# A change to a kernel

A Trainium2 kernel in Tile for eight cores. Each change is traced through the code before it is run; then its result is given, and at the end why.

## The inputs

From the reference program:

~~~python
D_MODEL = 2048
BATCH = 1
SEQ = 512
DEPTH = 1
GRID_W = 64
CTX_LEN = 256
EPS = 1e-6
N_MOD = 6
M_HEADS = 4
M_HEAD_DIM = 256
M_WIDTH = M_HEADS * M_HEAD_DIM
M_CHUNK = 64
M_GATES = 4 * M_HEADS
M_COLS = 4 * M_WIDTH + M_GATES
CV_WIDTH = D_MODEL - M_WIDTH
CV_KSIZE = 31
CV_COLS = 2 * CV_WIDTH
D_MIX = M_WIDTH + CV_WIDTH
N_COLS = M_COLS + CV_COLS
PEER_HEADS = 8
PEER_NKEYS = 128
PEER_EXPERTS = PEER_NKEYS * PEER_NKEYS
PEER_QDIM = 256
PEER_HALF = PEER_QDIM // 2
PEER_TOPK = 16
PEER_BLOCK = 128
kernel_name = 'hybrid_mlstm_conformer_peer_dit'
_drawn_inputs = setup_float32
def setup_float32(seed: int = 0) -> dict:
    key = jax.random.key(0)
    ks = jax.random.split(key, 24)
    D = D_MODEL
    def nrm(k, shape, s):
        return jax.random.normal(k, shape, jnp.float32) * s
    gate_base = jnp.concatenate([jnp.zeros((M_HEADS,), jnp.float32), jnp.linspace(3.0, 6.0, M_HEADS, dtype=jnp.float32),
                                 jnp.zeros((M_HEADS,), jnp.float32), jnp.linspace(3.0, 6.0, M_HEADS, dtype=jnp.float32)])
    return {
        'x': nrm(ks[0], (BATCH, SEQ, D), 1.0),
        'c': nrm(ks[1], (BATCH, D), 1.0),
        'ctx': nrm(ks[2], (BATCH, CTX_LEN, D), 1.0),
        'c_ctx': nrm(ks[3], (D,), 1.0),
        'w_mod': nrm(ks[4], (DEPTH, D, N_MOD * D), 0.5 * D ** -0.5),
        'b_mod': nrm(ks[5], (DEPTH, N_MOD * D), 0.02),
        'g_mix': 1.0 + nrm(ks[6], (DEPTH, D), 0.02),
        'g_ffn': 1.0 + nrm(ks[7], (DEPTH, D), 0.02),
        'w_in': nrm(ks[8], (DEPTH, D, N_COLS), D ** -0.5),
        'b_gate': gate_base + nrm(ks[9], (DEPTH, M_GATES), 0.1),
        'g_mhn': 1.0 + nrm(ks[10], (DEPTH, M_WIDTH), 0.02),
        'conv_w': nrm(ks[11], (DEPTH, CV_KSIZE, CV_WIDTH), CV_KSIZE ** -0.5),
        'conv_b': nrm(ks[12], (DEPTH, CV_WIDTH), 0.02),
        'cn_g': 1.0 + nrm(ks[13], (DEPTH, CV_WIDTH), 0.02),
        'cn_b': nrm(ks[14], (DEPTH, CV_WIDTH), 0.02),
        'w_out': nrm(ks[15], (DEPTH, D_MIX, D), D_MIX ** -0.5),
        'w_query': nrm(ks[16], (DEPTH, D, PEER_HEADS * PEER_QDIM), D ** -0.5),
        'sub_keys': nrm(ks[17], (DEPTH, 2, PEER_NKEYS, PEER_HALF), PEER_HALF ** -0.5),
        'u_emb': nrm(ks[18], (DEPTH, PEER_EXPERTS, D), D ** -0.5),
        'v_emb': nrm(ks[19], (DEPTH, PEER_EXPERTS, D), 1.0),
        'g_final': 1.0 + nrm(ks[20], (D,), 0.02),
    }
def setup_float32(seed=0):
    import zlib
    import numpy as np
    out = dict(_drawn_inputs(seed))
    spreads = {}
    factors = {'g_mix': 3.34,
     'g_mhn': 67.899,
     'conv_b': 4.159,
     'cn_g': 56.284,
     'cn_b': 60.404,
     'g_final': 23.435,
     'g_ffn': 11.752}
    for name, (base, spread) in spreads.items():
        noise = np.random.default_rng([zlib.crc32(name.encode()), seed]).standard_normal(out[name].shape)
        drawn = base * np.exp(spread * noise) if base else spread * noise
        out[name] = __import__('jax').numpy.asarray(drawn.astype(out[name].dtype))
    for name, factor in factors.items():
        out[name] = (out[name] * factor).astype(out[name].dtype)
    return out
def setup_inputs():
    return {k: jnp.asarray(v).astype(jnp.bfloat16) for k, v in setup_float32(0).items()}
~~~

## The kernel

This version passes the check below. Parts that the changes do not touch are left out, as marked.

~~~python
import ml_dtypes
import numpy as np
import concourse.bass as bass
import concourse.tile as tile
from concourse import mybir
from concourse.kernels.custom_comms.mesh import (
    tile_mesh_allgather_device,
    tile_mesh_alltoall_device,
    tile_mesh_einops_device,
)
BF = mybir.dt.bfloat16
F32 = mybir.dt.float32
U32 = mybir.dt.uint32
ACT = mybir.ActivationFunctionType
OP = mybir.AluOpType
GROUPS = [list(range(8))]
EPS = 1e-6
BIG = 1e30
POOL = 184 * 1024
ALL8 = ("core_a", "core_b", "hbm")
ET = mybir.EngineType
def input_shard_spec():
    return {
        "w_out": (None, None, ALL8),
        "w_query": (None, None, ALL8),
        "u_emb": (None, ALL8, None),
        "v_emb": (None, ALL8, None),
        "b_gate": (None, None),
    }
def tables():
    ident = np.eye(128, dtype=np.float32)
    iota = np.tile(np.arange(128, dtype=np.float32)[None, :], (128, 1))
    blk = (np.arange(128)[:, None] % 16 == np.arange(128)[None, :] % 16).astype(np.float32)
    s = np.arange(512).reshape(4, 128)
    mask = np.zeros((2, 128, 2, 4, 256), np.float32)
# ... lines 36 to 42 left out
def kernel(tc: tile.TileContext, ins: dict, outs: list) -> None:
    nc = tc.nc
    pid = nc.partition_id()
    head = pid // 2
# ... lines 47 to 49 left out
    t_iota = nc.inline_tensor(iota_np, name="t_iota")
    t_blk = nc.inline_tensor(blk_np, name="t_blk")
# ... lines 52 to 54 left out
    out = outs[0][0]
    def ag(o, i, pat, stream=None, **sizes):
        tile_mesh_allgather_device(tc, o, i, pat, sizes=sizes or None, replica_groups=GROUPS, stream=stream)
    def a2a(o, i, pat, stream=None, **sizes):
        tile_mesh_alltoall_device(tc, o, i, pat, sizes=sizes or None, replica_groups=GROUPS, stream=stream)
    from contextlib import ExitStack
    with ExitStack() as es:
        cp = es.enter_context(tc.sbuf_pool(name="cp", bufs=1))
        pp = es.enter_context(tc.psum_pool(name="pp", bufs=1))
        es.enter_context(tc.manual_schedule(engines={ET.PE, ET.DVE, ET.Activation}))
        dp = es.enter_context(tc.tile_pool(name="dp", bufs=1, space=bass.MemoryType.DRAM))
        size_of = {BF: 2, F32: 4, U32: 4}
        holes = [(0, POOL)]
        placed = {}
        def alloc(n, top=False):
            cand = [h for h in holes if h[1] - h[0] >= n]
            assert cand, (n, holes, sorted((v[0], v[1], k) for k, v in placed.items() if v[1] > 700))
            h = cand[-1] if top else cand[0]
            holes.remove(h)
            off = h[1] - n if top else h[0]
            rest = (h[0], off) if top else (off + n, h[1])
            if rest[1] > rest[0]:
                holes.append(rest)
            holes.sort()
            return off
        def give(off, n):
            holes.append((off, off + n))
            holes.sort()
            out_ = []
            for a, b in holes:
                if out_ and out_[-1][1] == a:
                    out_[-1] = (out_[-1][0], b)
                else:
                    out_.append((a, b))
            holes[:] = out_
        def T(shape, dt, name, bufs=1, top=False, off=None):
            n = int(np.prod(shape[1:])) * size_of[dt]
            n = (n + 31) // 32 * 32
            if name not in placed:
                placed[name] = (alloc(n * bufs, top) if off is None else off, n * bufs, off is None)
            return cp.tile(shape, dt, name=name, tag=name, bufs=bufs, offset=placed[name][0])
        def free(*names):
            for x in names:
                off, n, own = placed.pop(x)
                if own:
                    give(off, n)
        def after(dma, *insts):
            for x in insts:
                tc.add_manual_dep(
                    dma.ins, x.ins.name,
                    mybir.DependencyInfo(mybir.DependencyClass.Sync, mybir.DependencyReason.SCHED_ONLY),
                    reason="keep the queues free for the exchange",
                )
        def mm(shape=(128, 512), name="mm"):
            return pp.tile(list(shape), F32, name=name, tag="mm", bufs=3)
        def sm(shape=(128, 512), name="sm"):
            return pp.tile(list(shape), F32, name=name, tag="sm", bufs=3)
        def tpb(shape, name="tp"):
            return pp.tile(list(shape), BF, name=name, tag="tp", bufs=2)
        rowsC = T([32, 128], BF, "rowsC")
        rowsD = T([20, 128], BF, "rowsD")
        rowsB = T([46, 128], BF, "rowsB")
        def ldrow(t, r0, n, src, eng):
            eng.dma_start(out=t[r0 : r0 + n, :], in_=src.rearrange("(a p) -> a p", p=128))
        def ld256(name, src):
            w = T([128, 16, 256], BF, name)
            return w, nc.sync.dma_start(out=w[:], in_=src)
        def ld128(name, c0):
            w = T([128, 16, 128], BF, name)
            return w, nc.sync.dma_start(out=w[:], in_=w_in[:, :, bass.ds(c0, 128)])
        def mod_cols(j):
            return w_mod[:, :, bass.ds(pid * 256 + j * 2048, 256)]
        identf = T([128, 128], F32, "identf")
# ... lines 128 to 134 left out
        w_sc1, _ = ld256("wm1", mod_cols(1))
        mhalf = T([128, 8], F32, "mhalf")
        ones_f = T([128, 1], F32, "ones_f")
        ones_b = T([128, 1], BF, "ones_b")
        ident = T([128, 128], BF, "ident")
        sil = T([128, 4, 16], BF, "sil")
        colsC = T([128, 32], F32, "colsC")
        colsD = T([128, 20], F32, "colsD")
        cols = T([128, 46], F32, "cols")
        scol = T([128, 16, 2], F32, "scol")
        SH = T([128, 16, 4], BF, "SH")
        ss = T([128, 6, 2], F32, "ss")
        rt = T([128, 6], F32, "rt")
        xh = T([128, 16, 768], BF, "xh")
        xl = T([128, 16, 768], BF, "xl")
        for nm, n in (("wk", 4096), ("wvg", 4224), ("wq", 8192), ("wca", 4096), ("wcb", 4096), ("wo", 8192)):
            placed[nm] = (alloc(n), n, True)
        xt = T([128, 6, 2048], BF, "xt", top=True)
        def ldx(h):
            hc = slice(h * 1024, h * 1024 + 1024)
            r = [nc.sync.dma_start(out=xt[:, 0:2, hc], in_=ins["ctx"][0][:, hc].rearrange("(a p) c -> p a c", p=128))]
            for a in range(2):
                r.append(nc.sync.dma_start(out=xt[:, 2 + 2 * a : 4 + 2 * a, hc], in_=ins["x"][0][a * 256 : a * 256 + 256, hc].rearrange("(a p) c -> p a c", p=128)))
            return r
        ldx(0)
        nc.vector.memset(ones_f[:], 1.0)
        nc.vector.memset(ones_b[:], 1.0)
        nc.gpsimd.memset(mhalf[:], -0.5)
        upad = T([128, 8, 94], BF, "upad")
        nc.gpsimd.memset(upad[:], 0.0)
        C_GFFN, C_GMHN, C_CB, C_CG, C_CBB, C_BM, C_CW = 0, 2, 4, 5, 6, 7, 15
        ldrow(rowsB, 0, 2, ins["g_ffn"][0][bass.ds(pid * 256, 256)], nc.gpsimd)
        ldrow(rowsB, 2, 2, ins["g_mhn"][0][bass.ds(head * 256, 256)], nc.gpsimd)
        ldrow(rowsB, 4, 1, ins["conv_b"][0][bass.ds(pid * 128, 128)], nc.gpsimd)
        ldrow(rowsB, 5, 1, ins["cn_g"][0][bass.ds(pid * 128, 128)], nc.gpsimd)
        ldrow(rowsB, 6, 1, ins["cn_b"][0][bass.ds(pid * 128, 128)], nc.gpsimd)
        for j in range(2, 6):
            ldrow(rowsB, 3 + 2 * j, 2, ins["b_mod"][0][bass.ds(pid * 256 + j * 2048, 256)], nc.gpsimd)
        nc.gpsimd.dma_start(out=rowsB[15:46, :], in_=ins["conv_w"][0][:, bass.ds(pid * 128, 128)])
        nc.vector.tensor_copy(ident[:], identf[:])
        cps_c = tpb([128, 32], "colsC_ps")
        nc.tensor.transpose(cps_c[:], rowsC[:], ident[:32, :32])
        nc.vector.tensor_copy(colsC[:], cps_c[:])
# ... lines 178 to 183 left out
        nc.vector.tensor_sub(sil[:, 2:4, :], silv, sil[:, 0:2, :])
        def mod_own(w, bias, name):
            ps = sm((128, 2, 4), "mod_ps")
            for a in range(2):
                for k in range(16):
                    nc.tensor.matmul(ps[:, a, :], w[:, k, a * 128 : a * 128 + 128], sil[:, :, k], start=(k == 0), stop=(k == 15))
            t = T([128, 2, 2], F32, "modt", bufs=2)
            o = T([128, 2, 2], F32, name)
            nc.vector.tensor_copy(t[:], ps[:, :, 2:4])
            nc.vector.tensor_add(o[:], ps[:, :, 0:2], t[:])
            last[0] = nc.vector.tensor_tensor(o[:], o[:], bias.unsqueeze(2).to_broadcast([128, 2, 2]), op=OP.add)
            return o
        last = [None]
        bgc = T([128, 1], F32, "bgc")
        bgb = T([128, 1], BF, "bgb")
        nc.gpsimd.memset(bgb[:], 0.0)
        GROW = (0, 64, 32, 96)
# ... lines 201 to 204 left out
        selm = T([64, 2, 128], F32, "selm")
        nc.gpsimd.memset(selm[:], 0.0)
        for d in range(2):
            nc.gpsimd.memset(selm[32 * d : 32 * d + 1, d, :], 1.0)
        cps_d = tpb([128, 20], "colsD_ps")
        nc.tensor.transpose(cps_d[:], rowsD[:], ident[:20, :20])
        nc.vector.tensor_copy(colsD[:], cps_d[:])
        m_sc1 = mod_own(w_sc1, colsD[:, 18:20], "m_sc1")
        for d in ldx(1):
            after(d, last[0])
        scall = T([128, 8, 2, 2], F32, "scall")
        ag(scall[:], m_sc1[:], "R p c v -> S p R c v", "a")
        def stat(tt, h, eng):
            hc = slice(h * 1024, h * 1024 + 1024)
            if eng == "a":
                junk = T([128, 1024], BF, "junk", top=True)
                nc.scalar.activation(junk[:], xt[:, tt, hc], ACT.Square, accum_out=ss[:, tt, h : h + 1])
            else:
                junkv = T([128, 1024], BF, "junkv", top=True)
                nc.vector.scalar_tensor_tensor(
                    junkv[:], xt[:, tt, hc], 1.0, xt[:, tt, hc], op0=OP.mult, op1=OP.mult, accum_out=ss[:, tt, h : h + 1]
                )
        for tt in range(6):
            stat(tt, 0, "avaava"[tt])
        gmixb = colsD[:, 0:16].rearrange("p (r a) -> p r a", a=2).unsqueeze(3).to_broadcast([128, 8, 2, 2])
        sc4 = scol[:].rearrange("p (r a) v -> p r a v", a=2)
        nc.vector.tensor_scalar(sc4, scall[:], 1.0, None, op0=OP.add)
# ... lines 232 to 234 left out
        w_sh1, _ = ld256("wm0", mod_cols(0))
# ... lines 236 to 241 left out
        def xpose(k):
            ps = xps[k] = pp.tile([128, 768], BF, name="xps", tag=("tp", "sm")[k % 2], bufs=(2, 3)[k % 2])
            for tt in range(6):
                nc.tensor.transpose(ps[:, tt * 128 : tt * 128 + 128], xt[:, tt, k * 128 : k * 128 + 128], ident[:])
        def xevac(k):
            ps = xps[k]
            for v, sl in ((0, slice(256, 768)), (1, slice(0, 256))):
                nc.scalar.activation(xh[:, k, sl], ps[:, sl], ACT.Copy, scale=scol[:, k, v : v + 1])
            for v, sl in ((0, slice(256, 768)), (1, slice(0, 256))):
                nc.vector.scalar_tensor_tensor(xl[:, k, sl], ps[:, sl], scol[:, k, v : v + 1], xh[:, k, sl], op0=OP.mult, op1=OP.subtract)
# ... lines 252 to 276 left out
        Rbc = T([128, 768], F32, "Rbc")
        Ro = T([128, 256], F32, "Ro")
        Rq = T([128, 256], F32, "Rq")
        def bcast_rows(dst_ps, col):
            nc.tensor.matmul(dst_ps, col.to_broadcast([128, 128]), identf[:], start=True, stop=True)
# ... lines 282 to 291 left out
        wq, d = ld256("wq", w_in[:, :, bass.ds(head * 256, 256)])
        after(d, have_sh)
        wcb, _ = ld128("wcb", pid * 128 + 5136)
        wca, _ = ld128("wca", pid * 128 + 4112)
        free("xt", "junk", "junkv", "wm1", "sg", "silf", "scall")
        KT = T([128, 2, 2, 768], BF, "KT")
        QT = T([128, 2, 2, 256], BF, "QT")
        V = T([128, 6, 256], BF, "V")
        so = T([128, 2, 256], F32, "so")
        acol = T([128, 6, 2], F32, "acol")
        emx = T([128, 2, 2], F32, "emx")
        Mb = T([128, 2, 256], F32, "Mb")
        diag = T([128, 31, 128], BF, "diag")
        mask = T([128, 2, 4, 256], BF, "mask")
        def bias_cols(w, ct, name):
            ps = sm((128, 4), "bps")
            for k in range(16):
                nc.tensor.matmul(ps[:], w[:, k, ct * 128 : ct * 128 + 128], SH[:, k, :], start=(k == 0), stop=(k == 15))
            b = T([128, 2], F32, name)
            tmp = T([128, 2], F32, "btmp", bufs=2)
            nc.vector.tensor_copy(tmp[:], ps[:, 2:4])
            nc.vector.tensor_add(b[:], ps[:, 0:2], tmp[:])
            return b
        def evac_hl(ps, n, R, bias, hi_dst, lo_dst):
            t = T([128, 512], F32, "evt", bufs=3)
            nc.vector.tensor_tensor(t[:, 0:n], ps, R, op=OP.mult)
            nc.scalar.activation(hi_dst, t[:, 0:n], ACT.Identity, bias=bias)
            nc.vector.scalar_tensor_tensor(lo_dst, t[:, 0:n], bias, hi_dst, op0=OP.add, op1=OP.subtract)
# ... lines 320 to 325 left out
        kd = dp.tile([8, 128, 2, 768], BF, name="kd", tag="kd")
# ... lines 327 to 336 left out
        irow = T([64, 768], F32, "irow")
# ... lines 338 to 341 left out
        Mo = T([64, 256], F32, "Mo")
        exo = T([64, 256], F32, "exo")
# ... lines 344 to 381 left out
        for tt in range(6):
            v = 1 if tt < 2 else 0
            nc.vector.scalar_tensor_tensor(Vo[:, tt, :], vps[tt // 3][:, tt % 3, 0:128], rt[:, tt : tt + 1], vb[:, v, :], op0=OP.mult, op1=OP.add)
        vd = dp.tile([8, 128, 6, 128], BF, name="vd", tag="vd")
        ag(vd[:], Vo[:], "R p a e -> S R p a e", "k2")
        for r in range(2):
            dv = nc.sync.dma_start(out=V[:, :, r * 128 : r * 128 + 128], in_=vd[bass.ds(head * 2 + r, 1), :, :, :].rearrange("o p a e -> (o p) a e"))
        wo, _ = ld256("wo", w_in[:, :, bass.ds(head * 256 + 3072, 256)])
        nc.sync.dma_start(out=mask[:], in_=t_mask[bass.ds(half, 1), :, :].rearrange("o p (d j t) -> (o p) d j t", d=2, j=4))
        nc.vector.scalar_tensor_tensor(lf[:], frow[:], 0.0, lf[:], op0=OP.min, op1=OP.subtract)
        def scan(dst, src, o0, o1):
            nc.vector.tensor_tensor_scan(dst[0:1, :], src[0:1, :], src[0:1, :], 0.0, op0=o0, op1=o1)
            a, b = slice(0, 256), slice(256, 768)
            nc.vector.tensor_tensor_scan(
                dst[32:33, a][:, ::-1], src[32:33, a][:, ::-1], src[32:33, a][:, ::-1], 0.0, op0=o0, op1=o1
            )
            nc.vector.tensor_tensor_scan(
                dst[32:33, b][:, ::-1], src[32:33, b][:, ::-1], src[32:33, b][:, ::-1], dst[32:33, 0:1], op0=o0, op1=o1
            )
        scan(Bc, lf, OP.add, OP.bypass)
        own = bass.ds(256 + half * 256, 256)
        qev = []
        for ct in range(2):
# ... lines 405 to 428 left out
            upad[:, :, 15:79], tabs[1][0][:].rearrange("p (a b) -> p a b", a=8), tabs[1][1][:, 0:1],
            tabs[0][0][:].rearrange("p (a b) -> p a b", a=8), op0=OP.add, op1=OP.mult,
        )
        acol_ps = sm((128, 6, 2), "acol_ps")
        for tt in range(6):
            nc.tensor.matmul(acol_ps[:, tt, :], irow[:, tt * 128 : tt * 128 + 128], selm[:, :, 0], start=True, stop=True)
        nc.vector.tensor_copy(acol[:], acol_ps[:])
        ecol_ps = sm((128, 2, 2), "ecol_ps")
        for t2 in range(2):
            nc.tensor.matmul(ecol_ps[:, t2, :], exo[:, t2 * 128 : t2 * 128 + 128], selm[:, :, 0], start=True, stop=True)
        Mb_ps = sm((128, 2, 256), "Mb_ps")
        for d in range(2):
            nc.tensor.matmul(Mb_ps[:, d, :], selm[:, d, :], Mo[:], start=True, stop=True)
        nc.vector.tensor_copy(Mb[:], Mb_ps[:])
        sop = []
        for ct in range(2):
            ob = bias_cols(wo, ct, f"ob{ct}")
            ps = mm()
            for k in range(16):
                nc.tensor.matmul(ps[:, 0:256], wo[:, k, ct * 128 : ct * 128 + 128], xh[:, k, own], start=(k == 0), stop=(k == 15))
            t = T([128, 512], F32, "evt", bufs=3)
            nc.vector.tensor_tensor(t[:, 0:256], ps[:, 0:256], Ro[:], op=OP.mult)
            nc.scalar.activation(so[:, ct, :], t[:, 0:256], ACT.Sigmoid, bias=ob[:, 0:1])
        nc.scalar.activation(emx[:], ecol_ps[:], ACT.Exp, scale=-1.0)
        free("wm0", "m_sh1", "wk", "wvg", "wg", "wgz", "KTo", "Vo", "gt", "frow", "lf", "Bc", "vb")
        free("irow", "Mo", "exo", "selm", "Ro", "Rq", "Rbc", "evt", "xh", "xl", "wq", "wca", "wcb", "wo")
        uT_off = alloc(64 * 1024)
        un_off = alloc(12 * 1024)
        w_late = {}
        for j in (2, 4, 3, 5):
            w_late[j], d = ld256(f"wm{j}", mod_cols(j))
            after(d, dv)
        xo = T([128, 4, 256], BF, "xo")
        nc.sync.dma_start(out=xo[:], in_=ins["x"][0][:, bass.ds(pid * 256, 256)].rearrange("(a p) c -> p a c", p=128))
        skn = T([128, 2, 128], BF, "skn")
        nc.sync.dma_start(out=skn[:], in_=ins["sub_keys"][0].rearrange("q n d -> n q d"))
        u_e = ins["u_emb"][0]
        uts = []
        def fill(n):
            for _ in range(n):
                i = len(uts)
                if i == 16:
                    return
                un = T([128, 2048], BF, "un", bufs=3, off=un_off)
                nc.sync.dma_start(out=un[:], in_=u_e[i * 128 : i * 128 + 128, :])
                uT = T([128, 16, 128], BF, f"uT{i}", off=uT_off + i * 4096)
                for kk in range(2):
                    ps = tpb([128, 8, 128])
                    for k in range(8):
                        nc.tensor.transpose(ps[:, k, :], un[:, (kk * 8 + k) * 128 : (kk * 8 + k + 1) * 128], ident[:])
                    if kk == 0:
                        nc.vector.tensor_copy(uT[:, 0:8, :], ps[:])
                    else:
                        nc.scalar.copy(uT[:, 8:16, :], ps[:])
                uts.append(uT)
        num = [T([128, 2, 256], F32, f"num{d}") for d in range(2)]
        W = T([128, 2, 6, 256], F32, "W")
        Ssb = T([128, 6, 256], F32, "Ssb")
        Pb = T([128, 2, 6, 256], BF, "Pb")
        for st in range(6):
# ... lines 489 to 494 left out
            for d in range(2):
                if st < 2:
                    nc.scalar.activation(W[:, d, st, :], Mb[:, d, :], ACT.Exp, scale=-1.0, bias=acol[:, st, d : d + 1])
                else:
                    nc.vector.scalar_tensor_tensor(
                        W[:, d, st, :], Mb[:, d, :], acol[:, st, d : d + 1], mask[:, d, st - 2, :], op0=OP.subtract, op1=OP.max
                    )
                    nc.scalar.activation(W[:, d, st, :], W[:, d, st, :], ACT.Exp, scale=-1.0)
            nc.scalar.copy(Ssb[:, st, :], ps[:, 0:256])
        cps = mm(name="cps")
        for j in range(31):
            nc.tensor.matmul(cps[:].rearrange("p (a b) -> p a b", a=8), diag[:, j, :], upad[:, :, j : j + 64], start=(j == 0), stop=(j == 30))
        y = T([128, 2, 512], F32, "y")
        cbias = cols[:, C_CB : C_CB + 1]
        den_ps = sm((128, 2, 2), "den_ps")
        for d in range(2):
            for st in range(6):
                nc.vector.tensor_mul(W[:, d, st, :], Ssb[:, st, :], W[:, d, st, :])
                if st % 3 == 0:
                    nc.gpsimd.tensor_copy(Pb[:, d, st, :], W[:, d, st, :])
                else:
                    nc.scalar.copy(Pb[:, d, st, :], W[:, d, st, :])
            if d == 0:
                nc.scalar.activation(y[:, 0, :], cps[:], ACT.Identity, bias=cbias)
                nc.scalar.activation(y[:, 1, :], cps[:], ACT.Square, bias=cbias)
                cst_ps = sm((128, 2, 4), "cst_ps")
                for j in range(2):
                    for tt in range(4):
                        nc.tensor.matmul(cst_ps[:, j, tt : tt + 1], y[:, j, tt * 128 : tt * 128 + 128], ones_f[:, 0:1], start=True, stop=True)
                csto = T([128, 8], F32, "csto")
                nc.vector.tensor_copy(csto[:], cst_ps[:].rearrange("p a b -> p (a b)"))
                csta = T([128, 8, 8], F32, "csta")
                ag(csta[:], csto[:], "R p f -> S p R f", "c")
            for t2 in range(2):
                nps = mm(name="nps")
                for st in range(6):
                    nc.tensor.matmul(den_ps[:, d, t2 : t2 + 1], W[:, d, st, t2 * 128 : t2 * 128 + 128], ones_f[:, 0:1], start=(st == 0), stop=(st == 5))
                for st in range(6):
                    nc.tensor.matmul(nps[:, 0:256], Pb[:, d, st, t2 * 128 : t2 * 128 + 128], V[:, st, :], start=(st == 0), stop=(st == 5))
                nc.scalar.copy(num[d][:, t2, :], nps[:, 0:256])
        dinv = T([128, 2, 2], F32, "dinv")
        nc.scalar.activation(dinv[:], den_ps[:], ACT.Abs)
        nc.vector.tensor_tensor(dinv[:], dinv[:], emx[:].rearrange("p t d -> p d t"), op=OP.max)
        nc.vector.reciprocal(dinv[:], dinv[:])
        hss = T([128, 2], F32, "hss")
        hfs = []
        for t2 in range(2):
            hf = T([128, 256], F32, "hf", bufs=2)
            nc.vector.tensor_scalar(hf[:], num[0][:, t2, :], dinv[:, 0, t2 : t2 + 1], None, op0=OP.mult)
            nc.vector.scalar_tensor_tensor(hf[:], num[1][:, t2, :], dinv[:, 1, t2 : t2 + 1], hf[:], op0=OP.mult, op1=OP.add)
            hj = T([128, 256], BF, "hj", bufs=2)
            nc.scalar.activation(hj[:], hf[:], ACT.Square, accum_out=hss[:, t2 : t2 + 1])
            hfs.append(hf)
        cst = T([128, 8], F32, "cst")
        nc.vector.tensor_reduce(cst[:], csta[:].rearrange("p r f -> p f r"), axis=mybir.AxisListType.X, op=OP.add)
        nc.vector.tensor_scalar(cst[:], cst[:], 1.0 / 1024, None, op0=OP.mult)
        cmu = cst[:, 0:4]
        crs = T([128, 4], F32, "crs")
        nc.vector.tensor_mul(crs[:], cmu, cmu)
        nc.vector.tensor_sub(crs[:], cst[:, 4:8], crs[:])
        nc.vector.tensor_scalar(crs[:], crs[:], 0.0, EPS, op0=OP.max, op1=OP.add)
        nc.vector.tensor_scalar(hss[:], hss[:], 1.0 / 256, EPS, op0=OP.mult, op1=OP.add)
        nc.gpsimd.tensor_tensor(hss[:], hss[:], mhalf[:, 0:2], op=OP.pow)
        nc.gpsimd.tensor_tensor(crs[:], crs[:], mhalf[:, 0:4], op=OP.pow)
        m_ga1 = mod_own(w_late[2], cols[:, C_BM : C_BM + 2], "m_ga1")
        m_sc2 = mod_own(w_late[4], cols[:, C_BM + 4 : C_BM + 6], "m_sc2")
        hT_ps = tpb([128, 2, 256], "hT_ps")
        mT = T([128, 2, 256], BF, "mT")
        for t2 in range(2):
# ... lines 564 to 568 left out
            nc.vector.scalar_tensor_tensor(
                mT[:, et, :], hT_ps[:, et, :], cols[:, C_GMHN + et : C_GMHN + et + 1], so[:, et, :], op0=OP.mult, op1=OP.mult
            )
        free("wm2", "wm4")
        mall = T([128, 8, 2, 256], BF, "mall")
        cvall = T([128, 8, 512], BF, "cvall")
        ag(mall[:], mT[:], "R p e t -> S p R e t", "m")
        cb_ps = [sm((128, 4, 128), "cb_ps") for _ in range(2)]
        for tt in range(4):
            bcast_rows(cb_ps[0][:, tt, :], cst[:, tt : tt + 1])
        for tt in range(4):
# ... lines 580 to 584 left out
        cvT = T([128, 512], BF, "cvT")
        nc.vector.tensor_mul(cvT[:], y[:, 0, :], y[:, 1, :])
        ag(cvall[:], cvT[:], "R p t -> S p R t", "c")
        m_sh2 = mod_own(w_late[3], cols[:, C_BM + 2 : C_BM + 4], "m_sh2")
        m_ga2 = mod_own(w_late[5], cols[:, C_BM + 6 : C_BM + 8], "m_ga2")
        gs2 = T([128, 2], F32, "gs2")
        nc.vector.scalar_tensor_tensor(gs2[:], m_sc2[:, :, 0], 1.0, cols[:, C_GFFN : C_GFFN + 2], op0=OP.add, op1=OP.mult)
        free("wm3", "wm5")
        wout, _ = ld256("wout", ins["w_out"][0].rearrange("(k p) c -> p k c", p=128))
        wq2, _ = ld256("wq2", ins["w_query"][0].rearrange("(k p) c -> p k c", p=128))
        xd = T([128, 2, 512], BF, "xd")
        for ct in range(2):
            ps = tpb([128, 512], "xo_ps")
# ... lines 598 to 603 left out
            nc.tensor.transpose(sk_ps[:, q, :], skn[:, q, :], ident[:])
        nc.vector.tensor_copy(skT[:], sk_ps[:])
        fill(3)
        free("mask", "num0", "num1", "W", "Ssb", "Pb", "dinv", "hss", "hf", "hj", "hn", "mT")
        free("KT", "QT", "V", "so", "upad", "Mb", "diag")
        x1T = T([128, 2, 512], F32, "x1T")
        sq2_ps = sm((128, 2, 4), "sq2_ps")
        for ct in range(2):
# ... lines 612 to 636 left out
        for tt in range(4):
# ... lines 638 to 640 left out
        for ct in range(2):
# ... lines 642 to 644 left out
            nc.scalar.activation(h2o[:], t[:], ACT.Identity, scale=gs2[:, ct : ct + 1], bias=m_sh2[:, ct, 0:1])
            ag(h2[:, ct, :, :], h2o[:], "R p t -> S p R t", f"h{ct}")
        fill(8)
        iota = T([128, 128], BF, "iota")
        nc.gpsimd.dma_start(out=iota[:], in_=t_iota[:, :])
        blk = T([128, 128], F32, "blk")
        nc.gpsimd.dma_start(out=blk[:], in_=t_blk[:, :])
        gfb = T([128, 256], BF, "gfb")
        gsrc = ins["g_final"][:].rearrange("(g f) -> g f", g=8)
        for g in range(8):
            nc.gpsimd.dma_start(out=gfb[g * 16 : g * 16 + 16, :], in_=gsrc[g : g + 1, :].to_broadcast([16, 256]))
        free("xd", "wout", "mall", "cvall")
        gact = T([128, 16, 512], BF, "gact")
        G = [T([128, 8, 16, 16], BF, f"G{tt}") for tt in range(4)]
        def h2k(j):
            return h2[:, j // 8, j % 8, :]
        def kof(j):
            return (j % 8) * 2 + j // 8
# ... lines 663 to 672 left out
        def x1_exchange():
            for tt in range(4):
                ps = sm((128, 256), "x1ps")
                for ct in range(2):
                    nc.tensor.transpose(ps[:, ct * 128 : ct * 128 + 128], x1T[:, ct, tt * 128 : tt * 128 + 128], identf[:])
                nc.scalar.copy(x1t[:, tt, :], ps[:])
            a2a(x1o[:], x1t[:], "R (S t) a f -> S (R t) a f", "c")
            ga_ps = sm((16, 2, 128), "ga_ps")
            for a in range(2):
                nc.tensor.matmul(ga_ps[:, a, :], m_ga2[:, a, 0:1].to_broadcast([128, 16]), identf[:], start=True, stop=True)
            nc.scalar.copy(gao[:], ga_ps[:].rearrange("p a b -> p (a b)"))
            ag(ga2[:], gao[:], "R t f -> S (R t) f", "c")
        free("wq2", "h2t", "h2o", "sq")
        give(un_off, 12 * 1024)
        s4 = T([128, 4, 2, 128], F32, "s4")
        for nm in ("Ew", "Q", "Qr", "P1"):
            placed[nm] = (alloc(8192), 8192, True)
        st_ = {}
        def scores(tt):
            ps = sm((128, 2, 128), "s_ps")
            for q in range(2):
                nc.tensor.matmul(ps[:, q, :], qT[:, q, tt * 128 : tt * 128 + 128], skT[:, q, :], start=True, stop=True)
            nc.scalar.copy(s4[:, tt, :, :], ps[:])
        def topk(tt):
# ... lines 697 to 705 left out
            E = T([128, 128], BF, "E", bufs=2)
# ... lines 707 to 720 left out
            Z = T([128, 1], F32, "Z", bufs=2)
# ... lines 722 to 740 left out
            Q = T([128, 16, 128], BF, "Q", bufs=2)
# ... lines 742 to 748 left out
        def index_exchange(tt):
            scT_ps = sm((16, 128), "scT_ps")
            nc.tensor.transpose(scT_ps[:], st_[tt][0][:], identf[:])
            scT = T([16, 128], BF, "scT", bufs=2)
            nc.scalar.copy(scT[:], scT_ps[:])
            sr = T([128, 16], BF, "sr", bufs=2)
            a2a(sr[:], scT[:].rearrange("p (s t) -> p s t", s=8), "R a S t -> S (R a) t", "q")
            st_[tt].append(sr)
        def onehot(tt):
            P1 = T([128, 16, 128], BF, "P1", bufs=2)
            nc.vector.tensor_tensor(
                P1[:], iota[:].unsqueeze(1).to_broadcast([128, 16, 128]), st_[tt][2][:].unsqueeze(2).to_broadcast([128, 16, 128]), op=OP.is_equal
            )
            st_[tt].append(P1)
# ... lines 763 to 778 left out
        def ffn1(i):
            fill(i + 1 - len(uts))
            ps = mm()
            for j in range(16):
                nc.tensor.matmul(ps[:], uts[i][:, kof(j), :], h2k(j), start=(j == 0), stop=(j == 15))
            nc.scalar.activation(gact[:, i, :], ps[:], ACT.Gelu)
            if i % 2:
                v2 = T([128, 2, 2048], BF, f"v{i - 1}", off=uT_off + (i - 1) * 4096)
                nc.sync.dma_start(out=v2[:], in_=v_e[:, i - 1 : i + 1, :])
                vts[i - 1], vts[i] = v2[:, 0, :], v2[:, 1, :]
        for tt in range(4):
# ... lines 790 to 822 left out
        def make_act(tt, groups):
            if tt not in acts:
                acts[tt] = T([128, 16, 128], BF, "act", bufs=2)
            for g in groups:
                gi = slice(4 * g, 4 * g + 4)
                nc.vector.tensor_tensor(
                    acts[tt][:, gi, :].rearrange("p i (r t) -> p i r t", r=8),
                    gact[:, gi, tt * 128 : tt * 128 + 128].rearrange("p i (r t) -> p i r t", r=8),
                    G[tt][:, :, gi, :].rearrange("p r i t -> p i r t"), op=OP.mult,
                )
        make_act(0, range(4))
        gates_out(3)
        for tt in range(4):
# ... lines 836 to 854 left out
~~~

## The check

Each version is built for the chip and then run in the instruction-level simulator with its race detector on. The run must end, and the outputs must be finite and agree with the reference within bounds. A version can fail by a data race, a semaphore race, a deadlock, NaN or inf, wrong values, a read of memory that it has not written, or a refusal by the build. The simulator fills memory that was never written with NaN and refuses most reads of bytes that still belong to an earlier tile. Tile gives a tile its slot at its first write; tiles of one tag take their slots in the order in which the code first writes them, while other ready work may be reordered; a deadlock over slots is found when the kernel is built.

## Change 1, to the kernel above

~~~diff
--- before.py
+++ after.py
@@ -16,7 +16,7 @@
 GROUPS = [list(range(8))]
 EPS = 1e-6
 BIG = 1e30
-POOL = 184 * 1024
+POOL = 190 * 1024
 ALL8 = ("core_a", "core_b", "hbm")
 ET = mybir.EngineType
 def input_shard_spec():
@@ -61,7 +61,7 @@
     with ExitStack() as es:
         cp = es.enter_context(tc.sbuf_pool(name="cp", bufs=1))
         pp = es.enter_context(tc.psum_pool(name="pp", bufs=1))
-        es.enter_context(tc.manual_schedule(engines={ET.PE, ET.DVE, ET.Activation}))
+        es.enter_context(tc.manual_schedule(engines={ET.PE, ET.DVE, ET.Activation, ET.SP}))
         dp = es.enter_context(tc.tile_pool(name="dp", bufs=1, space=bass.MemoryType.DRAM))
         size_of = {BF: 2, F32: 4, U32: 4}
         holes = [(0, POOL)]
@@ -160,17 +160,6 @@
         nc.vector.memset(ones_f[:], 1.0)
         nc.vector.memset(ones_b[:], 1.0)
         nc.gpsimd.memset(mhalf[:], -0.5)
-        upad = T([128, 8, 94], BF, "upad")
-        nc.gpsimd.memset(upad[:], 0.0)
-        C_GFFN, C_GMHN, C_CB, C_CG, C_CBB, C_BM, C_CW = 0, 2, 4, 5, 6, 7, 15
-        ldrow(rowsB, 0, 2, ins["g_ffn"][0][bass.ds(pid * 256, 256)], nc.gpsimd)
-        ldrow(rowsB, 2, 2, ins["g_mhn"][0][bass.ds(head * 256, 256)], nc.gpsimd)
-        ldrow(rowsB, 4, 1, ins["conv_b"][0][bass.ds(pid * 128, 128)], nc.gpsimd)
-        ldrow(rowsB, 5, 1, ins["cn_g"][0][bass.ds(pid * 128, 128)], nc.gpsimd)
-        ldrow(rowsB, 6, 1, ins["cn_b"][0][bass.ds(pid * 128, 128)], nc.gpsimd)
-        for j in range(2, 6):
-            ldrow(rowsB, 3 + 2 * j, 2, ins["b_mod"][0][bass.ds(pid * 256 + j * 2048, 256)], nc.gpsimd)
-        nc.gpsimd.dma_start(out=rowsB[15:46, :], in_=ins["conv_w"][0][:, bass.ds(pid * 128, 128)])
         nc.vector.tensor_copy(ident[:], identf[:])
         cps_c = tpb([128, 32], "colsC_ps")
         nc.tensor.transpose(cps_c[:], rowsC[:], ident[:32, :32])
@@ -194,6 +183,24 @@
             last[0] = nc.vector.tensor_tensor(o[:], o[:], bias.unsqueeze(2).to_broadcast([128, 2, 2]), op=OP.add)
             return o
         last = [None]
+        cps_d = tpb([128, 20], "colsD_ps")
+        nc.tensor.transpose(cps_d[:], rowsD[:], ident[:20, :20])
+        nc.vector.tensor_copy(colsD[:], cps_d[:])
+        m_sc1 = mod_own(w_sc1, colsD[:, 18:20], "m_sc1")
+        xh1 = ldx(1)
+        scall = T([128, 8, 2, 2], F32, "scall")
+        ag(scall[:], m_sc1[:], "R p c v -> S p R c v", "a")
+        upad = T([128, 8, 94], BF, "upad")
+        nc.gpsimd.memset(upad[:], 0.0)
+        C_GFFN, C_GMHN, C_CB, C_CG, C_CBB, C_BM, C_CW = 0, 2, 4, 5, 6, 7, 15
+        ldrow(rowsB, 0, 2, ins["g_ffn"][0][bass.ds(pid * 256, 256)], nc.gpsimd)
+        ldrow(rowsB, 2, 2, ins["g_mhn"][0][bass.ds(head * 256, 256)], nc.gpsimd)
+        ldrow(rowsB, 4, 1, ins["conv_b"][0][bass.ds(pid * 128, 128)], nc.gpsimd)
+        ldrow(rowsB, 5, 1, ins["cn_g"][0][bass.ds(pid * 128, 128)], nc.gpsimd)
+        ldrow(rowsB, 6, 1, ins["cn_b"][0][bass.ds(pid * 128, 128)], nc.gpsimd)
+        for j in range(2, 6):
+            ldrow(rowsB, 3 + 2 * j, 2, ins["b_mod"][0][bass.ds(pid * 256 + j * 2048, 256)], nc.gpsimd)
+        nc.gpsimd.dma_start(out=rowsB[15:46, :], in_=ins["conv_w"][0][:, bass.ds(pid * 128, 128)])
         bgc = T([128, 1], F32, "bgc")
         bgb = T([128, 1], BF, "bgb")
         nc.gpsimd.memset(bgb[:], 0.0)
@@ -206,14 +213,6 @@
         nc.gpsimd.memset(selm[:], 0.0)
         for d in range(2):
             nc.gpsimd.memset(selm[32 * d : 32 * d + 1, d, :], 1.0)
-        cps_d = tpb([128, 20], "colsD_ps")
-        nc.tensor.transpose(cps_d[:], rowsD[:], ident[:20, :20])
-        nc.vector.tensor_copy(colsD[:], cps_d[:])
-        m_sc1 = mod_own(w_sc1, colsD[:, 18:20], "m_sc1")
-        for d in ldx(1):
-            after(d, last[0])
-        scall = T([128, 8, 2, 2], F32, "scall")
-        ag(scall[:], m_sc1[:], "R p c v -> S p R c v", "a")
         def stat(tt, h, eng):
             hc = slice(h * 1024, h * 1024 + 1024)
             if eng == "a":
@@ -221,11 +220,14 @@
                 nc.scalar.activation(junk[:], xt[:, tt, hc], ACT.Square, accum_out=ss[:, tt, h : h + 1])
             else:
                 junkv = T([128, 1024], BF, "junkv", top=True)
-                nc.vector.scalar_tensor_tensor(
+                return nc.vector.scalar_tensor_tensor(
                     junkv[:], xt[:, tt, hc], 1.0, xt[:, tt, hc], op0=OP.mult, op1=OP.mult, accum_out=ss[:, tt, h : h + 1]
                 )
         for tt in range(6):
-            stat(tt, 0, "avaava"[tt])
+            lv = stat(tt, 0, "avaava"[tt]) or (tt and lv)
+            if tt == 1:
+                for d in xh1[1:]:
+                    after(d, lv)
         gmixb = colsD[:, 0:16].rearrange("p (r a) -> p r a", a=2).unsqueeze(3).to_broadcast([128, 8, 2, 2])
         sc4 = scol[:].rearrange("p (r a) v -> p r a v", a=2)
         nc.vector.tensor_scalar(sc4, scall[:], 1.0, None, op0=OP.add)
@@ -296,7 +298,8 @@
         free("xt", "junk", "junkv", "wm1", "sg", "silf", "scall")
         KT = T([128, 2, 2, 768], BF, "KT")
         QT = T([128, 2, 2, 256], BF, "QT")
-        V = T([128, 6, 256], BF, "V")
+        V = T([128, 6, 257], BF, "V")
+        nc.gpsimd.memset(V[:, :, 256:257], 1.0)
         so = T([128, 2, 256], F32, "so")
         acol = T([128, 6, 2], F32, "acol")
         emx = T([128, 2, 2], F32, "emx")
@@ -388,6 +391,9 @@
             dv = nc.sync.dma_start(out=V[:, :, r * 128 : r * 128 + 128], in_=vd[bass.ds(head * 2 + r, 1), :, :, :].rearrange("o p a e -> (o p) a e"))
         wo, _ = ld256("wo", w_in[:, :, bass.ds(head * 256 + 3072, 256)])
         nc.sync.dma_start(out=mask[:], in_=t_mask[bass.ds(half, 1), :, :].rearrange("o p (d j t) -> (o p) d j t", d=2, j=4))
+        w_late = {}
+        for j in (2, 4, 3):
+            w_late[j], _ = ld256(f"wm{j}", mod_cols(j))
         nc.vector.scalar_tensor_tensor(lf[:], frow[:], 0.0, lf[:], op0=OP.min, op1=OP.subtract)
         def scan(dst, src, o0, o1):
             nc.vector.tensor_tensor_scan(dst[0:1, :], src[0:1, :], src[0:1, :], 0.0, op0=o0, op1=o1)
@@ -429,6 +435,10 @@
             upad[:, :, 15:79], tabs[1][0][:].rearrange("p (a b) -> p a b", a=8), tabs[1][1][:, 0:1],
             tabs[0][0][:].rearrange("p (a b) -> p a b", a=8), op0=OP.add, op1=OP.mult,
         )
+        m_ga1 = mod_own(w_late[2], cols[:, C_BM : C_BM + 2], "m_ga1")
+        m_sc2 = mod_own(w_late[4], cols[:, C_BM + 4 : C_BM + 6], "m_sc2")
+        m_sh2 = mod_own(w_late[3], cols[:, C_BM + 2 : C_BM + 4], "m_sh2")
+        free("wm2", "wm3", "wm4")
         acol_ps = sm((128, 6, 2), "acol_ps")
         for tt in range(6):
             nc.tensor.matmul(acol_ps[:, tt, :], irow[:, tt * 128 : tt * 128 + 128], selm[:, :, 0], start=True, stop=True)
@@ -440,28 +450,22 @@
         for d in range(2):
             nc.tensor.matmul(Mb_ps[:, d, :], selm[:, d, :], Mo[:], start=True, stop=True)
         nc.vector.tensor_copy(Mb[:], Mb_ps[:])
-        sop = []
-        for ct in range(2):
-            ob = bias_cols(wo, ct, f"ob{ct}")
-            ps = mm()
-            for k in range(16):
-                nc.tensor.matmul(ps[:, 0:256], wo[:, k, ct * 128 : ct * 128 + 128], xh[:, k, own], start=(k == 0), stop=(k == 15))
-            t = T([128, 512], F32, "evt", bufs=3)
-            nc.vector.tensor_tensor(t[:, 0:256], ps[:, 0:256], Ro[:], op=OP.mult)
-            nc.scalar.activation(so[:, ct, :], t[:, 0:256], ACT.Sigmoid, bias=ob[:, 0:1])
+        cps = mm(name="cps")
+        for j in range(31):
+            nc.tensor.matmul(cps[:].rearrange("p (a b) -> p a b", a=8), diag[:, j, :], upad[:, :, j : j + 64], start=(j == 0), stop=(j == 30))
         nc.scalar.activation(emx[:], ecol_ps[:], ACT.Exp, scale=-1.0)
         free("wm0", "m_sh1", "wk", "wvg", "wg", "wgz", "KTo", "Vo", "gt", "frow", "lf", "Bc", "vb")
-        free("irow", "Mo", "exo", "selm", "Ro", "Rq", "Rbc", "evt", "xh", "xl", "wq", "wca", "wcb", "wo")
+        free("irow", "Mo", "exo", "selm", "Rq", "Rbc", "xl", "wq", "wca", "wcb")
+        give(placed["xh"][0], placed["xh"][1])
         uT_off = alloc(64 * 1024)
         un_off = alloc(12 * 1024)
-        w_late = {}
-        for j in (2, 4, 3, 5):
-            w_late[j], d = ld256(f"wm{j}", mod_cols(j))
-            after(d, dv)
+        w_late[5], _ = ld256("wm5", mod_cols(5))
         xo = T([128, 4, 256], BF, "xo")
         nc.sync.dma_start(out=xo[:], in_=ins["x"][0][:, bass.ds(pid * 256, 256)].rearrange("(a p) c -> p a c", p=128))
         skn = T([128, 2, 128], BF, "skn")
         nc.sync.dma_start(out=skn[:], in_=ins["sub_keys"][0].rearrange("q n d -> n q d"))
+        wout, _ = ld256("wout", ins["w_out"][0].rearrange("(k p) c -> p k c", p=128))
+        wq2, _ = ld256("wq2", ins["w_query"][0].rearrange("(k p) c -> p k c", p=128))
         u_e = ins["u_emb"][0]
         uts = []
         def fill(n):
@@ -481,7 +485,15 @@
                     else:
                         nc.scalar.copy(uT[:, 8:16, :], ps[:])
                 uts.append(uT)
-        num = [T([128, 2, 256], F32, f"num{d}") for d in range(2)]
+        def oproj(ct):
+            ob = bias_cols(wo, ct, f"ob{ct}")
+            ps = mm()
+            for k in range(16):
+                nc.tensor.matmul(ps[:, 0:256], wo[:, k, ct * 128 : ct * 128 + 128], xh[:, k, own], start=(k == 0), stop=(k == 15))
+            t = T([128, 512], F32, "evt", bufs=3)
+            nc.vector.tensor_tensor(t[:, 0:256], ps[:, 0:256], Ro[:], op=OP.mult)
+            nc.scalar.activation(so[:, ct, :], t[:, 0:256], ACT.Sigmoid, bias=ob[:, 0:1])
+        num = [T([128, 2, 257], F32, f"num{d}") for d in range(2)]
         W = T([128, 2, 6, 256], F32, "W")
         Ssb = T([128, 6, 256], F32, "Ssb")
         Pb = T([128, 2, 6, 256], BF, "Pb")
@@ -501,50 +513,50 @@
                     )
                     nc.scalar.activation(W[:, d, st, :], W[:, d, st, :], ACT.Exp, scale=-1.0)
             nc.scalar.copy(Ssb[:, st, :], ps[:, 0:256])
-        cps = mm(name="cps")
-        for j in range(31):
-            nc.tensor.matmul(cps[:].rearrange("p (a b) -> p a b", a=8), diag[:, j, :], upad[:, :, j : j + 64], start=(j == 0), stop=(j == 30))
         y = T([128, 2, 512], F32, "y")
         cbias = cols[:, C_CB : C_CB + 1]
-        den_ps = sm((128, 2, 2), "den_ps")
+        nc.scalar.activation(y[:, 0, :], cps[:], ACT.Identity, bias=cbias)
+        nc.scalar.activation(y[:, 1, :], cps[:], ACT.Square, bias=cbias)
+        cst_ps = sm((128, 2, 4), "cst_ps")
+        for j in range(2):
+            for tt in range(4):
+                nc.tensor.matmul(cst_ps[:, j, tt : tt + 1], y[:, j, tt * 128 : tt * 128 + 128], ones_f[:, 0:1], start=True, stop=True)
+        csto = T([128, 8], F32, "csto")
+        nc.vector.tensor_copy(csto[:], cst_ps[:].rearrange("p a b -> p (a b)"))
+        csta = T([128, 8, 8], F32, "csta")
+        ag(csta[:], csto[:], "R p f -> S p R f", "c")
         for d in range(2):
             for st in range(6):
-                nc.vector.tensor_mul(W[:, d, st, :], Ssb[:, st, :], W[:, d, st, :])
-                if st % 3 == 0:
-                    nc.gpsimd.tensor_copy(Pb[:, d, st, :], W[:, d, st, :])
-                else:
-                    nc.scalar.copy(Pb[:, d, st, :], W[:, d, st, :])
-            if d == 0:
-                nc.scalar.activation(y[:, 0, :], cps[:], ACT.Identity, bias=cbias)
-                nc.scalar.activation(y[:, 1, :], cps[:], ACT.Square, bias=cbias)
-                cst_ps = sm((128, 2, 4), "cst_ps")
-                for j in range(2):
-                    for tt in range(4):
-                        nc.tensor.matmul(cst_ps[:, j, tt : tt + 1], y[:, j, tt * 128 : tt * 128 + 128], ones_f[:, 0:1], start=True, stop=True)
-                csto = T([128, 8], F32, "csto")
-                nc.vector.tensor_copy(csto[:], cst_ps[:].rearrange("p a b -> p (a b)"))
-                csta = T([128, 8, 8], F32, "csta")
-                ag(csta[:], csto[:], "R p f -> S p R f", "c")
+                nc.vector.tensor_mul(Pb[:, d, st, :], Ssb[:, st, :], W[:, d, st, :])
+        nps = {}
+        def numer(d):
             for t2 in range(2):
-                nps = mm(name="nps")
+                ps = nps[d, t2] = mm((128, 257), "nps")
                 for st in range(6):
-                    nc.tensor.matmul(den_ps[:, d, t2 : t2 + 1], W[:, d, st, t2 * 128 : t2 * 128 + 128], ones_f[:, 0:1], start=(st == 0), stop=(st == 5))
-                for st in range(6):
-                    nc.tensor.matmul(nps[:, 0:256], Pb[:, d, st, t2 * 128 : t2 * 128 + 128], V[:, st, :], start=(st == 0), stop=(st == 5))
-                nc.scalar.copy(num[d][:, t2, :], nps[:, 0:256])
+                    nc.tensor.matmul(ps[:], Pb[:, d, st, t2 * 128 : t2 * 128 + 128], V[:, st, :], start=(st == 0), stop=(st == 5))
+                nc.scalar.copy(num[d][:, t2, :], ps[:])
+        oproj(0)
+        numer(0)
+        oproj(1)
+        numer(1)
+        placed.pop("xh")
+        free("wo", "Ro", "evt")
         dinv = T([128, 2, 2], F32, "dinv")
-        nc.scalar.activation(dinv[:], den_ps[:], ACT.Abs)
+        for d in range(2):
+            nc.scalar.activation(dinv[:, d, :], num[d][:, :, 256], ACT.Abs)
         nc.vector.tensor_tensor(dinv[:], dinv[:], emx[:].rearrange("p t d -> p d t"), op=OP.max)
         nc.vector.reciprocal(dinv[:], dinv[:])
         hss = T([128, 2], F32, "hss")
         hfs = []
         for t2 in range(2):
             hf = T([128, 256], F32, "hf", bufs=2)
-            nc.vector.tensor_scalar(hf[:], num[0][:, t2, :], dinv[:, 0, t2 : t2 + 1], None, op0=OP.mult)
-            nc.vector.scalar_tensor_tensor(hf[:], num[1][:, t2, :], dinv[:, 1, t2 : t2 + 1], hf[:], op0=OP.mult, op1=OP.add)
+            nc.vector.tensor_scalar(hf[:], num[0][:, t2, 0:256], dinv[:, 0, t2 : t2 + 1], None, op0=OP.mult)
+            nc.vector.scalar_tensor_tensor(hf[:], num[1][:, t2, 0:256], dinv[:, 1, t2 : t2 + 1], hf[:], op0=OP.mult, op1=OP.add)
             hj = T([128, 256], BF, "hj", bufs=2)
             nc.scalar.activation(hj[:], hf[:], ACT.Square, accum_out=hss[:, t2 : t2 + 1])
             hfs.append(hf)
+        nc.vector.tensor_scalar(hss[:], hss[:], 1.0 / 256, EPS, op0=OP.mult, op1=OP.add)
+        nc.gpsimd.tensor_tensor(hss[:], hss[:], mhalf[:, 0:2], op=OP.pow)
         cst = T([128, 8], F32, "cst")
         nc.vector.tensor_reduce(cst[:], csta[:].rearrange("p r f -> p f r"), axis=mybir.AxisListType.X, op=OP.add)
         nc.vector.tensor_scalar(cst[:], cst[:], 1.0 / 1024, None, op0=OP.mult)
@@ -553,11 +565,7 @@
         nc.vector.tensor_mul(crs[:], cmu, cmu)
         nc.vector.tensor_sub(crs[:], cst[:, 4:8], crs[:])
         nc.vector.tensor_scalar(crs[:], crs[:], 0.0, EPS, op0=OP.max, op1=OP.add)
-        nc.vector.tensor_scalar(hss[:], hss[:], 1.0 / 256, EPS, op0=OP.mult, op1=OP.add)
-        nc.gpsimd.tensor_tensor(hss[:], hss[:], mhalf[:, 0:2], op=OP.pow)
         nc.gpsimd.tensor_tensor(crs[:], crs[:], mhalf[:, 0:4], op=OP.pow)
-        m_ga1 = mod_own(w_late[2], cols[:, C_BM : C_BM + 2], "m_ga1")
-        m_sc2 = mod_own(w_late[4], cols[:, C_BM + 4 : C_BM + 6], "m_sc2")
         hT_ps = tpb([128, 2, 256], "hT_ps")
         mT = T([128, 2, 256], BF, "mT")
         for t2 in range(2):
@@ -569,7 +577,7 @@
             nc.vector.scalar_tensor_tensor(
                 mT[:, et, :], hT_ps[:, et, :], cols[:, C_GMHN + et : C_GMHN + et + 1], so[:, et, :], op0=OP.mult, op1=OP.mult
             )
-        free("wm2", "wm4")
+        free("W", "Ssb", "Pb", "KT", "QT", "mask")
         mall = T([128, 8, 2, 256], BF, "mall")
         cvall = T([128, 8, 512], BF, "cvall")
         ag(mall[:], mT[:], "R p e t -> S p R e t", "m")
@@ -585,13 +593,10 @@
         cvT = T([128, 512], BF, "cvT")
         nc.vector.tensor_mul(cvT[:], y[:, 0, :], y[:, 1, :])
         ag(cvall[:], cvT[:], "R p t -> S p R t", "c")
-        m_sh2 = mod_own(w_late[3], cols[:, C_BM + 2 : C_BM + 4], "m_sh2")
         m_ga2 = mod_own(w_late[5], cols[:, C_BM + 6 : C_BM + 8], "m_ga2")
         gs2 = T([128, 2], F32, "gs2")
         nc.vector.scalar_tensor_tensor(gs2[:], m_sc2[:, :, 0], 1.0, cols[:, C_GFFN : C_GFFN + 2], op0=OP.add, op1=OP.mult)
-        free("wm3", "wm5")
-        wout, _ = ld256("wout", ins["w_out"][0].rearrange("(k p) c -> p k c", p=128))
-        wq2, _ = ld256("wq2", ins["w_query"][0].rearrange("(k p) c -> p k c", p=128))
+        free("wm5")
         xd = T([128, 2, 512], BF, "xd")
         for ct in range(2):
             ps = tpb([128, 512], "xo_ps")
@@ -604,8 +609,8 @@
             nc.tensor.transpose(sk_ps[:, q, :], skn[:, q, :], ident[:])
         nc.vector.tensor_copy(skT[:], sk_ps[:])
         fill(3)
-        free("mask", "num0", "num1", "W", "Ssb", "Pb", "dinv", "hss", "hf", "hj", "hn", "mT")
-        free("KT", "QT", "V", "so", "upad", "Mb", "diag")
+        free("num0", "num1", "dinv", "hss", "hf", "hj", "hn", "mT")
+        free("V", "so", "upad", "Mb", "diag")
         x1T = T([128, 2, 512], F32, "x1T")
         sq2_ps = sm((128, 2, 4), "sq2_ps")
         for ct in range(2):
@@ -645,14 +650,6 @@
             nc.scalar.activation(h2o[:], t[:], ACT.Identity, scale=gs2[:, ct : ct + 1], bias=m_sh2[:, ct, 0:1])
             ag(h2[:, ct, :, :], h2o[:], "R p t -> S p R t", f"h{ct}")
         fill(8)
-        iota = T([128, 128], BF, "iota")
-        nc.gpsimd.dma_start(out=iota[:], in_=t_iota[:, :])
-        blk = T([128, 128], F32, "blk")
-        nc.gpsimd.dma_start(out=blk[:], in_=t_blk[:, :])
-        gfb = T([128, 256], BF, "gfb")
-        gsrc = ins["g_final"][:].rearrange("(g f) -> g f", g=8)
-        for g in range(8):
-            nc.gpsimd.dma_start(out=gfb[g * 16 : g * 16 + 16, :], in_=gsrc[g : g + 1, :].to_broadcast([16, 256]))
         free("xd", "wout", "mall", "cvall")
         gact = T([128, 16, 512], BF, "gact")
         G = [T([128, 8, 16, 16], BF, f"G{tt}") for tt in range(4)]
@@ -683,6 +680,14 @@
             nc.scalar.copy(gao[:], ga_ps[:].rearrange("p a b -> p (a b)"))
             ag(ga2[:], gao[:], "R t f -> S (R t) f", "c")
         free("wq2", "h2t", "h2o", "sq")
+        iota = T([128, 128], BF, "iota")
+        nc.sync.dma_start(out=iota[:], in_=t_iota[:, :])
+        blk = T([128, 128], F32, "blk")
+        nc.sync.dma_start(out=blk[:], in_=t_blk[:, :])
+        gfb = T([128, 256], BF, "gfb")
+        gsrc = ins["g_final"][:].rearrange("(g f) -> g f", g=8)
+        for g in range(8):
+            nc.sync.dma_start(out=gfb[g * 16 : g * 16 + 16, :], in_=gsrc[g : g + 1, :].to_broadcast([16, 256]))
         give(un_off, 12 * 1024)
         s4 = T([128, 4, 2, 128], F32, "s4")
         for nm in ("Ew", "Q", "Qr", "P1"):
~~~

### Trace

**Step 1. Hunks.**
- `POOL` 184 → 190 KiB.
- `manual_schedule` gains `ET.SP`, so the sync queue is held to code order.
- The `upad`, `rowsB` and `C_*` block moves below the first gather. `cps_d`, `m_sc1` and `ldx(1)` move above it.
- `stat` returns its DVE instruction, and `xh1[1:]` now depends on it.
- `V` widens to 257 columns, with a Pool memset of column 256.
- `wm2/wm4/wm3` load and are consumed earlier. The conv (`cps`, tag `mm`) moves ahead of the score loop.
- `xh`'s bytes are given back early. `wo`, `Ro`, `evt` stay live for `oproj`.
- `wout` and `wq2` load early.
- `den_ps` is removed. Products go directly to `Pb`, and `num` is 257 wide.
- `hss` arithmetic moves up and the frees move.
- `iota`, `blk`, `gfb` go to the sync queue, after `free("wq2", ...)`.

**Step 2. Can the forward dependency on `lv` close a cycle?** The SP queue issues `xh1[0]`, then `xh1[1]`, `xh1[2]`, which wait for `lv`. Trip tt=0: engine "a" returns `None`, so `lv = None or (0 and lv)` is 0 and the unbound name is never read. Trip tt=1: "v" returns the instruction, and the two edges are added. Trip tt=5: "a" gives `(5 and lv)`, still bound.

`lv` reads `xt[:, 1, 0:1024]`, elements 2048..3071 of the partition, written by the `ldx(0)` context load. `xh1[1]` writes from 5120 up and `xh1[2]` from 9216 up, so even a tracker working on spans sees no dependence of `lv` on them. `xh1[0]` spans 1024..4095, which encloses the read, but it is excluded by `xh1[1:]`. DVE work printed ahead of `lv` includes `colsD` and `m_sc1`, fed by earlier loads. The gather's result `scall` is first read after the stats. Lines 201 to 204 are left out; a sync load there feeding DVE would matter, but nothing printed shows one. No printed cycle.

**Step 3. The rest of the SP order.** `wq` waits on the earlier `have_sh`; `wcb`, `wca`, `dv`, `wo`, `mask` and `wm2/4/3` follow in code order. Consumers stand later in the code than their loads, and overwritten tiles have their last readers earlier. The removed `after(d, dv)` only kept the queues free; `wm5` is now behind `dv` on SP anyway. Its data dependency is independent of `dv`. Only `lv` pointed forward, and step 2 disposed of it.

**Step 4. Names moved.** `last` is bound before `mod_own` is called. `upad`, the `C_*` constants and `rowsB` are still set before their printed uses: `upad` at the conv input, `C_BM` at `m_ga1`. The transpose producing `cols` is in left-out lines whose place relative to the Q and conv work is unchanged. `diag` is also built in left-out lines; the only unprinted lines the conv jumps over are 489 to 494, in the score loop, so it cannot be closed wholly from print.

**Step 5. Does `cps` starve the `mm` tag?** Three slots: `cps` takes one and keeps it until the two `y` activations, after the score loop. If lines 489 to 494 draw `ps` from `mm`, six score tiles need slots meanwhile. Strict rotation would give st=2 the `cps` slot, a deadlock with in-order ACT.

But slots come from a free pool. The passing code confirms this: `acol_ps`, `ecol_ps`, `Mb_ps`, then two `bps` tiles, while `ecol_ps` is read only by `emx` after the sigmoid that needs the second `bps`. Rotation would have hung there. With a free pool, scores alternate on two slots, each released by `nc.scalar.copy(Ssb...)`. `y` then releases `cps` before `oproj(0)` and `numer`.

**Step 6. Is `xh` overwritten before `oproj` reads it?** `give(placed["xh"]...)` precedes `uT_off = alloc(64 * 1024)`. `xh`, `xl`, `wk`, `wvg`, `wq`, `wca`, `wcb` were laid out in a row: 24576 + 24576 + 4096 + 4224 + 8192 + 4096 + 4096 = 73856 bytes, and `wo` stays beyond. First fit needs 65536, and the printed items below `xh` hold nowhere near 64 KiB. So `uT` begins at or just below `xh` and covers it all; `wm5`, `wout`, `wq2`, `W`, `Pb` and the rest cannot land there. `uT0`..`uT5` are the tiles over `xh`, first written in `fill`. The first printed `fill(3)` comes after both `oproj` calls, and the overlap is ordered by tile release. `placed.pop("xh")` does not give the bytes twice. It closes on the printed call order, with 489 to 494 unseen.

**Step 7. Other frees.** `W, Ssb, Pb, KT, QT, mask` leave the later list and go once, after their last reads. `wm2/3/4` go once after three `mod_own` calls, `wm5` after `m_ga2`. `wo, Ro, evt` go after `oproj(1)`, and `SH` is never freed in print. No double `placed.pop`.

**Step 8. Space.** Near the score loop the printed names come to roughly 186 to 191 KB against 194560 bytes. Left-out tiles and holes keep an exact total from being formed, so the allocator's assertion is a residual risk. The pool of 190 KiB fits the roughly 208 KiB that the Trainium skill's SBUF page calls usable.

**Step 9. The ones column.** `V[:, :, 256:257]` is written by the Pool memset; the two `dv` loads write 0..127 and 128..255. All 257 columns are defined. The `nps` output is 257 × 4 = 1028 bytes, within one 2 KiB bank, and N=257 ≤ 512. `start=(st == 0)` covers data and denominator in one group. The Trainium skill's PSUM page says `first_mm` clears a whole bank; no second group shares this one. `num[d][:, :, 256]` is [128, 2], matching `dinv[:, d, :]`.

**Step 10. Precision.** The denominator now sums bf16 `Pb` in fp32, as the numerator already did. Rounding is about 2^-9 per term, `emx` floors the denominator, and the head normalisation divides out much of any scale error. Finite, and probably within bounds.

**Step 11. `hss`, `crs`, `csta`.** `hss` gets both accumulators before its affine step and its power on Pool. `csta` is gathered from `csto` earlier and reduced later. DVE reaches the `csto` copy after the W work and before the Pb products; PE's `cst_ps` needs only `y`. No circular wait.

**Step 12. Is `iota` legal on the sync queue?** The Trainium skill's DMA page allows a cast only from GpSimd. `iota` is a BF tile, and `tables` first makes a float32 array. The return of `tables` is left out. `mask` also starts as float32 yet loads to a BF tile through `nc.sync` in the passing code, so conversion to bf16 does occur among the hidden lines for that table. For `iota` print does not decide. `blk` is F32 on both sides; `gfb` is bf16 from bf16, with a legal repeated source.

**Step 13. Forecast.** No printed line yields a fault. The riskiest new access is `oproj` reading `xh` after its bytes were given away; the 64 KiB `uT` block absorbs them, and the printed `fill(3)` comes later. Residual doubts are a casting `iota` load and an allocator refusal. A pass is the likelier result.

Verdict before the run: it passes the check (chance of passing: 75 in 100).

### Result

The version was refused by the build.

~~~text
ValueError: only gpsimd can initiate dmas that cast (dtypes that differ, or float32r to float32r), but attempted to cast in_=AP(tensor=DRamTensorHandle(name='t_iota', shape=VecI64([128, 128]), dtype=dt.float32, base_partition=0, manual_sbuf_range=None, manual_base_name=None, donated_from=None), offset=0, ap=[[128, 128], [1, 128]], const_val=None, runtime_checks=(), dep_tracking_offset=None) to out=AP(tensor=Tile(name='iota_2204', shape=VecI64([128, 128]), dtype=dt.bfloat16, base_partition=0, manual_sbuf_range=None, manual_base_name=None, donated_from=None), offset=0, ap=[[128, 128], [1, 128]], const_val=None, runtime_checks=(), dep_tracking_offset=None)
~~~

## Trying a fix

Step 12 left this open. The message gives `t_iota` as float32 and the tile `iota_2204` as bfloat16; the change moved this load to `nc.sync`. A repair can issue the cast from `nc.gpsimd`, keeping tile and place. `gfb` casts nothing, and `blk`, likely float32 on both sides, stays too.

~~~diff
--- before.py
+++ after.py
@@ -682,5 +682,5 @@
         free("wq2", "h2t", "h2o", "sq")
         iota = T([128, 128], BF, "iota")
-        nc.sync.dma_start(out=iota[:], in_=t_iota[:, :])
+        nc.gpsimd.dma_start(out=iota[:], in_=t_iota[:, :])
         blk = T([128, 128], F32, "blk")
         nc.sync.dma_start(out=blk[:], in_=t_blk[:, :])
~~~

The casting load returns to the only queue that may cast, and `onehot` still waits for its data. The build had reached this line, so every earlier allocation succeeded. Still unseen are the later ones (among them `s4`, `Ew`, `Q`, `Qr`, `P1`), a table dtype of `t_blk` other than float32, a slot deadlock under the ordered sync queue, and the reuse of the bytes of `xh`. A pass remains the likelier result. Chance of passing: 72 in 100.

The patched version passed the check.

The run confirms that the patch cures the fault for the check, and that `blk` and `gfb` build on `nc.sync`; the try's "likely" for `blk` rested on how left-out lines bind `blk_np`. The later allocations, the ordered sync queue and the reuse of the bytes of `xh` passed only together, in the simulator and not on a chip. One queue move is given up, the `iota` load's; no other place needs mending.

## Why change 1 failed

The rule is that only a DMA issued from gpsimd may convert between dtypes. The builder enforces it, and the Trainium skill's DMA page gives it too: a cast during DMA belongs to the software descriptor path on GpSimd. Before the change this load was protected by its own queue, `nc.gpsimd.dma_start(out=iota[:], in_=t_iota[:, :])`, so the BF tile could be filled from a wider table.

On a chip. The build refuses this version, so no program exists and nothing reaches a chip.

The trace in hindsight. Step 12 stopped short. It named the right line and the right rule, then left the case open with "For `iota` print does not decide". It leaned on `mask`, another table, whose load into a BF tile on `nc.sync` passes; that says nothing about the dtype of `t_iota`.

Three printed lines pointed to the answer before the run, though the return of `tables` is left out. `tables` builds `iota = np.tile(np.arange(128, dtype=np.float32)[None, :], (128, 1))`. The kernel wraps `iota_np` by `nc.inline_tensor(iota_np, name="t_iota")`. The tile is BF. The earlier kernel's choice of gpsimd for this load fitted a cast as well.

Step 13 listed "a casting `iota` load" as a residual doubt and forecast a pass. Its sentence "No printed line yields a fault" did not hold, since the moved load is a printed line and is the one refused, and it ranked the read of `xh` in `oproj` as the greater risk.

Step 8's doubt about an allocator refusal did not come true: the patched version keeps the same allocations and passes. The ordering of step 2 and the reuse of the `xh` bytes of step 6 stand unchanged in it.

To carry over. When a change moves a DMA from gpsimd to any other queue, compare the source dtype with the destination tile's dtype for each moved load, following an inline table back to the line that creates its array; a cast must stay on gpsimd.
